# A change to a kernel

A Trainium2 kernel in Tile for eight cores. Each change is traced through the code before it is run; then its result is given, and at the end why.

## The reference

~~~python
import jax, jax.numpy as jnp
from jax import lax
import numpy as np
D_MODEL = 1024
BATCH = 1
SEQ = 1024
DEPTH = 1
ATT_HEAD_DIM = 64
ATT_HEADS = (D_MODEL // 2) // ATT_HEAD_DIM
ATT_W = ATT_HEADS * ATT_HEAD_DIM
IDX_HEADS = 4
IDX_DIM = 64
TOPK_MAX = 256
Q_BLOCK = 128
HG_KDIM = 128
HG_VDIM = 128
HG_HEADS = (D_MODEL // 2) // HG_VDIM
HG_W = HG_HEADS * HG_VDIM
HG_CHUNK = 64
MIX_W = ATT_W + HG_W
D_FF = 4 * D_MODEL
ROPE_THETA = 10000.0
ALPHA = (2.0 * DEPTH) ** 0.25
BETA = (8.0 * DEPTH) ** -0.25
LN_EPS = 1e-5
RMS_EPS = 1e-6
SPLIT_SIZES = (ATT_W, ATT_W, ATT_W,
               IDX_HEADS * IDX_DIM, IDX_DIM, IDX_HEADS,
               HG_HEADS * HG_KDIM, HG_HEADS * HG_KDIM,
               HG_W, HG_W)
N_IN_COLS = sum(SPLIT_SIZES)
kernel_name = "hymba_dsa_hgrn2_deepnorm"
def _split_points():
    pts, acc = [], 0
    for s in SPLIT_SIZES[:-1]:
        acc += s
        pts.append(acc)
    return pts
def layer_norm(x, g, b):
    xf = x.astype(jnp.float32)
    mu = jnp.mean(xf, axis=-1, keepdims=True)
    var = jnp.mean(jnp.square(xf - mu), axis=-1, keepdims=True)
    y = (xf - mu) * lax.rsqrt(var + LN_EPS) * g.astype(jnp.float32) + b.astype(jnp.float32)
    return y.astype(x.dtype)
def rope(x, pos):
    half = x.shape[-1] // 2
    inv = jnp.power(ROPE_THETA, -jnp.arange(half, dtype=jnp.float32) / half)
    ang = pos[:, None] * inv[None, :]
    cos = jnp.cos(ang)[None, :, None, :]
    sin = jnp.sin(ang)[None, :, None, :]
    xf = x.astype(jnp.float32)
    x1, x2 = xf[..., :half], xf[..., half:]
    return jnp.concatenate([x1 * cos - x2 * sin, x2 * cos + x1 * sin], axis=-1).astype(x.dtype)
def dsa_attention(q, k, v, iq, ik, iw):
    B, S, H, D = q.shape
    topk = min(TOPK_MAX, S // 4)
    n_blocks = S // Q_BLOCK
    kpos = jnp.arange(S, dtype=jnp.int32)
    bidx = jnp.arange(B, dtype=jnp.int32)[:, None, None]
    scale = D ** -0.5
    def block(i):
        start = i * Q_BLOCK
        qb = lax.dynamic_slice_in_dim(q, start, Q_BLOCK, axis=1)
        iqb = lax.dynamic_slice_in_dim(iq, start, Q_BLOCK, axis=1)
        iwb = lax.dynamic_slice_in_dim(iw, start, Q_BLOCK, axis=1)
        qpos = start + jnp.arange(Q_BLOCK, dtype=jnp.int32)
        logits = jnp.einsum('bqhd,bsd->bqhs', iqb, ik).astype(jnp.float32)
        score = jnp.einsum('bqh,bqhs->bqs', iwb.astype(jnp.float32), jax.nn.relu(logits))
        causal = kpos[None, :] <= qpos[:, None]
        score = jnp.where(causal[None], score, -jnp.inf)
        _, idx = lax.top_k(score, topk)
        valid = idx <= qpos[None, :, None]
        ks = k[bidx, idx]
        vs = v[bidx, idx]
        s = jnp.einsum('bqhd,bqkhd->bhqk', qb, ks).astype(jnp.float32) * scale
        s = jnp.where(valid[:, None], s, -jnp.inf)
        p = jax.nn.softmax(s, axis=-1).astype(v.dtype)
        return jnp.einsum('bhqk,bqkhd->bqhd', p, vs)
    out = lax.map(block, jnp.arange(n_blocks, dtype=jnp.int32))
    return out.transpose(1, 0, 2, 3, 4).reshape(B, S, H * D)
def hgrn2(q, f_logit, inp, gate, lb, norm_g):
    B, S, Hh, K = q.shape
    V = inp.shape[-1]
    C = HG_CHUNK
    N = S // C
    f = lb[None, None] + (1.0 - lb[None, None]) * jax.nn.sigmoid(f_logit.astype(jnp.float32))
    logf = jnp.log(f)
    kk = 1.0 - f
    def chunks(a):
        return a.reshape(B, N, C, Hh, a.shape[-1]).transpose(1, 0, 3, 2, 4)
    qc, kc, vc, lc = chunks(q.astype(jnp.float32)), chunks(kk), chunks(inp.astype(jnp.float32)), chunks(logf)
    tri = jnp.arange(C)[:, None] >= jnp.arange(C)[None, :]
    def step(state, xs):
        qh, kh, vh, lh = xs
        b = jnp.cumsum(lh, axis=-2)
        o_inter = jnp.einsum('bhck,bhkv->bhcv', qh * jnp.exp(b), state)
        diff = b[:, :, :, None, :] - b[:, :, None, :, :]
        decay = jnp.exp(jnp.where(tri[None, None, :, :, None], diff, -jnp.inf))
        a = jnp.einsum('bhtk,bhtsk,bhsk->bhts', qh, decay, kh)
        o = o_inter + jnp.einsum('bhts,bhsv->bhtv', a, vh)
        b_last = b[:, :, -1:, :]
        new_state = jnp.exp(b_last[:, :, 0, :])[..., None] * state + \
            jnp.einsum('bhsk,bhsv->bhkv', kh * jnp.exp(b_last - b), vh)
        return new_state, o
    s0 = jnp.zeros((B, Hh, K, V), jnp.float32)
    _, o = lax.scan(step, s0, (qc, kc, vc, lc))
    o = o.transpose(1, 0, 3, 2, 4).reshape(B, S, Hh, V)
    o = o * lax.rsqrt(jnp.mean(jnp.square(o), axis=-1, keepdims=True) + RMS_EPS) * norm_g.astype(jnp.float32)
    o = o * jax.nn.silu(gate.astype(jnp.float32))
    return o.reshape(B, S, Hh * V).astype(inp.dtype)
def setup_float32(seed: int = 0) -> dict:
    key = jax.random.key(0)
    ks = jax.random.split(key, 12)
    f32 = jnp.float32
    x = jax.random.normal(ks[0], (BATCH, SEQ, D_MODEL), f32)
    w_in = jax.random.normal(ks[1], (DEPTH, D_MODEL, N_IN_COLS), f32) * D_MODEL ** -0.5
    w_o = jax.random.normal(ks[2], (DEPTH, MIX_W, D_MODEL), f32) * (MIX_W ** -0.5 * BETA)
    lb_logits = jax.random.normal(ks[3], (DEPTH + 1, HG_HEADS, HG_KDIM), f32) * 0.5
    hg_norm_g = 1.0 + 0.02 * jax.random.normal(ks[4], (DEPTH, HG_HEADS, HG_VDIM), f32)
    ln1_g = 1.0 + 0.02 * jax.random.normal(ks[5], (DEPTH, D_MODEL), f32)
    ln1_b = 0.02 * jax.random.normal(ks[6], (DEPTH, D_MODEL), f32)
    w_up = jax.random.normal(ks[7], (DEPTH, D_MODEL, D_FF), f32) * D_MODEL ** -0.5
    w_down = jax.random.normal(ks[8], (DEPTH, D_FF, D_MODEL), f32) * (D_FF ** -0.5 * BETA)
    ln2_g = 1.0 + 0.02 * jax.random.normal(ks[9], (DEPTH, D_MODEL), f32)
    ln2_b = 0.02 * jax.random.normal(ks[10], (DEPTH, D_MODEL), f32)
    return {"x": x, "w_in": w_in, "w_o": w_o, "lb_logits": lb_logits, "hg_norm_g": hg_norm_g,
            "ln1_g": ln1_g, "ln1_b": ln1_b, "w_up": w_up, "w_down": w_down,
            "ln2_g": ln2_g, "ln2_b": ln2_b}
def reference_float32(x, w_in, w_o, lb_logits, hg_norm_g, ln1_g, ln1_b, w_up, w_down, ln2_g, ln2_b):
    B, S, _ = x.shape
    pos = jnp.arange(S, dtype=jnp.float32)
    lower_bounds = jnp.cumsum(jax.nn.softmax(lb_logits.astype(jnp.float32), axis=0), axis=0)
    idx_w_scale = (IDX_HEADS ** -0.5) * (IDX_DIM ** -0.5)
    for l in range(DEPTH):
        proj = x @ w_in[l]
        q, k, v, iq, ik, iw, hq, hf, hi, hg = jnp.split(proj, _split_points(), axis=-1)
        q = rope(q.reshape(B, S, ATT_HEADS, ATT_HEAD_DIM), pos)
        k = rope(k.reshape(B, S, ATT_HEADS, ATT_HEAD_DIM), pos)
        v = v.reshape(B, S, ATT_HEADS, ATT_HEAD_DIM)
        iq = rope(iq.reshape(B, S, IDX_HEADS, IDX_DIM), pos)
        ik = rope(ik.reshape(B, S, 1, IDX_DIM), pos)[:, :, 0, :]
        att = dsa_attention(q, k, v, iq, ik, iw * idx_w_scale)
        hgo = hgrn2(hq.reshape(B, S, HG_HEADS, HG_KDIM),
                    hf.reshape(B, S, HG_HEADS, HG_KDIM),
                    hi.reshape(B, S, HG_HEADS, HG_VDIM),
                    hg.reshape(B, S, HG_HEADS, HG_VDIM),
                    lower_bounds[l], hg_norm_g[l])
        mix = jnp.concatenate([att, hgo], axis=-1) @ w_o[l]
        x = layer_norm(ALPHA * x + mix, ln1_g[l], ln1_b[l])
        h = jnp.square(jax.nn.relu(x @ w_up[l])) @ w_down[l]
        x = layer_norm(ALPHA * x + h, ln2_g[l], ln2_b[l])
    return x
_drawn_inputs = setup_float32
def setup_float32(seed=0):
    import zlib
    import numpy as np
    out = dict(_drawn_inputs(seed))
    spreads = {}
    factors = {}
    for name, (base, spread) in spreads.items():
        noise = np.random.default_rng([zlib.crc32(name.encode()), seed]).standard_normal(out[name].shape)
        drawn = base * np.exp(spread * noise) if base else spread * noise
        out[name] = __import__('jax').numpy.asarray(drawn.astype(out[name].dtype))
    for name, factor in factors.items():
        out[name] = (out[name] * factor).astype(out[name].dtype)
    return out
def setup_inputs():
    return {k: jnp.asarray(v).astype(jnp.bfloat16) for k, v in setup_float32(0).items()}
def reference(**inputs):
    out = reference_float32(**{k: v.astype(jnp.float32) for k, v in inputs.items()})
    return jax.tree.map(lambda v: v.astype(jnp.bfloat16), out)
~~~

## The kernel

This version passes the check below. Parts that the changes do not touch are left out, as marked.

~~~python
import numpy as np
from ml_dtypes import bfloat16 as BFN
import concourse.bass as bass
from concourse import mybir
from concourse.alu_op_type import AluOpType as alu
from concourse.kernels.custom_comms.operand import DstId, remote_transfer
from concourse.libnrt import (
    TRN2_NUM_CORES_PER_NODE as NODE,
    PhysicalAddress,
    get_dma_mask_from_physical,
    logical_to_physical_core_id,
)
AF = mybir.ActivationFunctionType
BF = mybir.dt.bfloat16
F32 = mybir.dt.float32
AX = mybir.AxisListType
ET = mybir.EngineType
ALL = [list(range(8))]
K1, K2 = 7, 7
SB = float(2.0 ** 100)
W2 = 0.625
ALPHA = float(2.0 ** 0.25)
def input_shard_spec():
    return {"x": (None, ("core_a", "core_b", "hbm"), None)}
def _engines(mask):
    return bin(mask).count("1")
def _to_rank0(arm):
    phys_of = [logical_to_physical_core_id(lg, arm.node_id_4 & 1, trn_type="TRN2") for lg in range(NODE)]
    me = phys_of.index(arm.pa.phys)
    first = me - me % 8
    dst = phys_of[first]
    masks = [get_dma_mask_from_physical(phys_of[first + r], dst) for r in range(8)]
    pa = PhysicalAddress.from_phys(dst)
    return me % 8, masks[me % 8], DstId(rid=pa.rid, pnc=pa.pnc), [_engines(m) for m in masks]
# ... lines 35 to 52 left out
def kernel(tc, ins, outs):
    nc = tc.nc
    V, A, P, T, S = nc.vector, nc.scalar, nc.gpsimd, nc.tensor, nc.sync
# ... lines 56 to 64 left out
    with tc.sbuf_pool(name="wts", bufs=1) as wp, tc.sbuf_pool(name="act", bufs=1) as sp, \
            tc.sbuf_pool(name="rot", bufs=2) as rp, tc.sbuf_pool(name="prb", bufs=3) as ap, \
            tc.tile_pool(name="psb", bufs=2, space=bass.MemoryType.PSUM) as pb, \
            tc.tile_pool(name="psm", bufs=2, space=bass.MemoryType.PSUM) as pm, \
            tc.tile_pool(name="pst", bufs=2, space=bass.MemoryType.PSUM) as pt, \
            tc.manual_schedule(engines={ET.PE, ET.Activation, ET.DVE, ET.Pool, ET.SP}):
        def sync_dep(a, b, why):
            tc.add_manual_dep(a.ins, b.ins.name,
                              mybir.DependencyInfo(mybir.DependencyClass.Sync, mybir.DependencyReason.DATA), reason=why)
        def wload(name, tag, c0, n=512):
            wt = wp.tile([128, 8, n], BF, name=name, tag=tag)
            d = S.dma_start(out=wt[:], in_=w_in[:, :, c0:c0 + n])
            return wt, d
        ik_all = sp.tile([128, 8, 128], BF, name="ik_all", tag="key")
        ik_cc = tc.collective(replica_groups=ALL, shared_outs=[ik_all[:]], sems=1)
        cc = ik_cc.__enter__()
        x_sb = sp.tile([128, 1024], BF, name="x_sb")
        A.dma_start(out=x_sb[:], in_=ins["x"][0])
        idb = sp.tile([128, 128], BF, name="idb")
        A.dma_start(out=idb[:], in_=id_d[:, :])
        w_idx = wp.tile([128, 8, 324], BF, name="w_idx", tag="w_idx")
        A.dma_start(out=w_idx[:], in_=w_in[:, :, 1536:1860])
        pid = S.partition_id()
        A.preload_act_table_set("natural_log_exp_and_others")
        tab = sp.tile([128, 72 + 2 * (K1 + K2)], F32, name="tab")
        S.dma_start(out=tab[:], in_=tab_d[bass.ds(pid * 128, 128), :])
        sm8 = sp.tile([24, 128], BF, name="sm8")
# ... lines 92 to 96 left out
        ones = sp.tile([128, 1], BF, name="ones")
        P.memset(ones[:], 1.0)
        t0 = sp.tile([128, 3], F32, name="t0")
        P.memset(t0[:, 0:1], 0.5)
        P.memset(t0[:, 1:3], 0.0)
        epsr = sp.tile([128, 3], F32, name="epsr")
# ... lines 103 to 105 left out
        kx = sp.tile([128, 4, 640], BF, name="kx")
        P.memset(kx[:], 0.0)
        om = sp.tile([128, 8], F32, name="om")
        P.tensor_scalar(out=om[:], in0=mcol, scalar1=-1.0, scalar2=1.0, op0=alu.mult, op1=alu.add)
        def transposes(t, src, n, o=0):
            for i in range(n):
                T.transpose(t[:, o + i, :], src[:, i * 128:(i + 1) * 128], idb[:])
        def tps():
            return pt.tile([128, 8, 128], BF, name="tp")
        warm = sp.tile([128, 512], BF, name="warm")
        V.memset(warm[:], 0.0)
        def warmup(n):
            w_ps = pt.tile([128, 512], F32, name="wps", tag="tp")
            for i in range(n):
                T.matmul(w_ps[:], warm[:, 0:128], warm[:], start=(i == 0), stop=(i == n - 1))
# ... lines 121 to 124 left out
        xT = sp.tile([128, 8, 128], BF, name="xT", tag="xT")
        V.tensor_copy(xT[:], xt_ps[:])
        def rope(eng, dst, src, nh, tmp1, tmp2, parts=(0, 1)):
            s4 = src.rearrange("p (h t d) -> p h t d", t=2, d=32)
            a4 = tmp1.rearrange("p (h t d) -> p h t d", t=2, d=32)
            b4 = tmp2.rearrange("p (h t d) -> p h t d", t=2, d=32)
            d4 = dst.rearrange("p (h t d) -> p h t d", t=2, d=32)
            c4 = cos.unsqueeze(1).unsqueeze(1).to_broadcast([128, nh, 2, 32])
            s3 = sin.unsqueeze(1).to_broadcast([128, nh, 32])
            if 0 in parts:
                eng.tensor_tensor(out=a4, in0=s4, in1=c4, op=alu.mult)
            if 1 in parts:
                eng.tensor_tensor(out=b4[:, :, 0, :], in0=s4[:, :, 1, :], in1=s3, op=alu.mult)
                eng.tensor_tensor(out=b4[:, :, 1, :], in0=s4[:, :, 0, :], in1=s3, op=alu.mult)
                eng.tensor_tensor(out=d4[:, :, 0, :], in0=a4[:, :, 0, :], in1=b4[:, :, 0, :], op=alu.subtract)
                eng.tensor_tensor(out=d4[:, :, 1, :], in0=a4[:, :, 1, :], in1=b4[:, :, 1, :], op=alu.add)
        def proj_rows(w, n=512):
            ps = pm.tile([128, 512], F32, name="mm")
            for k in range(8):
                T.matmul(ps[:, 0:n], xT[:, k, :], w[:, k, :], start=(k == 0), stop=(k == 7))
            return ps
        def proj_cols(w):
            ps = pm.tile([128, 512], F32, name="mm")
            for h in range(4):
                for k in range(8):
                    T.matmul(ps[:, h * 128:(h + 1) * 128], w[:, k, h * 128:(h + 1) * 128], xT[:, k, :],
                             start=(k == 0), stop=(k == 7))
            return ps
        def allgather(dst, src, stream=None, before=None):
            with tc.collective(replica_groups=ALL, shared_outs=[dst], sems=1, stream=stream) as cc:
                (recv,) = cc.sems
                if before:
                    before()
                inc = cc.remote_dma_broadcast_einops(dst, src, remote_sem=recv, repeat="R p f -> S p R f")
                cc.wait_inc(recv, inc, acquire=[dst])
        ix_ps = pm.tile([128, 512], F32, name="mm")
        iq_p = pm.tile([128, 512], F32, name="mm")
# ... lines 162 to 165 left out
        ixr = sp.tile([128, 384], BF, name="ixr")
        r1 = sp.tile([128, 320], F32, name="r1", tag="h1")
        r2 = sp.tile([128, 320], F32, name="r2", tag="h2")
        rope(V, ixr[:, 256:320], ix_ps[:, 256:320], 1, r1[:, 256:320], r2[:, 256:320])
        V.tensor_copy(ixr[:, 320:384], ixr[:, 256:320])
        warmup(1)
        it_ps = tps()
        T.transpose(it_ps[:, 2, :], ixr[:, 256:384], idb[:])
        ik_mine = sp.tile([128, 128], BF, name="ik_mine")
        sent = V.tensor_copy(ik_mine[:], it_ps[:, 2, :])
        rope(V, ixr[:, 0:256], iq_p[:, 0:256], 4, r1[:, 0:256], r2[:, 0:256])
        ik_inc = cc.remote_dma_broadcast_einops(ik_all[:], ik_mine[:], remote_sem=cc.sems[0], repeat="R p f -> S p R f")
        cc.wait_inc(cc.sems[0], ik_inc, acquire=[ik_all[:]])
        ik_cc.__exit__(None, None, None)
        kv_all = sp.tile([128, 8, 1024], BF, name="kv_all", tag="kvall")
        dl_all = sp.tile([128, 8, 260], F32, name="dl_all")
# ... lines 182 to 185 left out
        cm = sp.tile([128, 1024], BF, name="cm", tag="cm")
        S.dma_start(out=cm[:], in_=cm_d[bass.ds(pid * 128, 128), :])
        k_ps = pm.tile([128, 512], F32, name="mm")
        def k_proj(ks):
            for k in ks:
                T.matmul(k_ps[:], xT[:, k, :], w_k[:, k, :], start=(k == 0), stop=(k == 7))
        iw = sp.tile([128, 4], F32, name="iw")
        V.tensor_copy(iw[:], ix_ps[:, 320:324])
        warmup(5)
        iq_ps = tps()
        transposes(iq_ps, ixr, 2)
        iqT = sp.tile([128, 2, 128], BF, name="iqT")
        A.copy(iqT[:], iq_ps[:, 0:2, :])
        T.transpose(iq_ps[:, 4, 0:24], sm8[:], idb[0:24, 0:24])
        smT = sp.tile([128, 24], F32, name="smT")
        lb = sp.tile([128, 8], F32, name="lb")
        k_r = sp.tile([128, 512], BF, name="k_r", tag="kqr")
        q1 = sp.tile([128, 512], F32, name="q1", tag="h4")
        q2 = sp.tile([128, 512], F32, name="q2", tag="h5")
        acc = sp.tile([128, 1024], F32, name="acc", tag="acc")
        rls = {}
        def logits(h):
            lg = pb.tile([128, 1024], F32, name="big")
            hs = (h % 2) * 64
            for c in range(2):
                T.matmul(lg[:, c * 512:(c + 1) * 512], iqT[hs:hs + 64, h // 2, :],
                         ik_all[hs:hs + 64, c * 4:(c + 1) * 4, :], start=True, stop=True)
            if h == 1:
                V.tensor_scalar(out=acc[:], in0=lg[:], scalar1=0.0, scalar2=iw[:, 1:2], op0=alu.max, op1=alu.mult)
            else:
                rls[h] = rp.tile([128, 1024], F32, name="rl", tag="rl")
                A.activation(out=rls[h][:], in_=lg[:], func=AF.Relu)
        def accumulate(h):
            V.scalar_tensor_tensor(out=acc[:], in0=rls[h][:], scalar=iw[:, h:h + 1], in1=acc[:], op0=alu.mult, op1=alu.add)
        logits(0)
        logits(1)
        k_proj(range(0, 6))
        V.tensor_copy(smT[:], iq_ps[:, 4, 0:24])
        V.tensor_tensor(out=lb[:, 0:4], in0=smT[:, 4:8], in1=smT[:, 0:4], op=alu.subtract)
        accumulate(0)
        logits(2)
        logits(3)
        k_proj(range(6, 8))
        k_sb = sp.tile([128, 512], F32, name="k_sb", tag="ksb")
        A.activation(out=lb[:, 4:8], in_=lb[:, 0:4], func=AF.Exp)
        V.tensor_scalar(out=lb[:, 4:8], in0=lb[:, 4:8], scalar1=1.0, scalar2=None, op0=alu.add)
        accumulate(2)
        V.reciprocal(out=lb[:, 0:4], in_=lb[:, 4:8])
        A.activation(out=rls[3][:], in_=rls[3][:], func=AF.Copy, scale=iw[:, 3:4])
        A.copy(k_sb[:], k_ps[:])
        rope(P, k_r[:], k_sb[:], 8, q1[:], q2[:])
        st = sp.tile([128, 8], F32, name="st")
        V.tensor_scalar(out=lb[:, 4:8], in0=lb[:, 0:4], scalar1=-1.0, scalar2=1.0, op0=alu.mult, op1=alu.add)
        V.tensor_tensor_reduce(out=acc[:], in0=acc[:], in1=rls[3][:], scale=1.0, scalar=3e38, op0=alu.add, op1=alu.min, accum_out=st[:, 0:1])
        f_ps = proj_cols(w_f)
        kt_ps = tps()
        transposes(kt_ps, k_r, 4)
        w_v, _ = wload("w_v", "u1", 1024)
        misc = sp.tile([128, 640], BF, name="misc")
        S.dma_start(out=misc[:], in_=misc_d[:, :])
# ... lines 246 to 250 left out
        ng = sp.tile([128, 512], BF, name="ng")
        S.dma_start(out=ng[:], in_=ins["hg_norm_g"][0].rearrange("h v -> (h v)").partition_broadcast(128))
        wo_sb = wp.tile([128, 8, 1024], BF, name="wo_sb")
        S.dma_start(out=wo_sb[:, 4:8], in_=w_o[:, 4:8])
        ea = sp.tile([128, 512], F32, name="ea", tag="h1")
        A.activation(out=ea[:], in_=f_ps[:], func=AF.Relu, bias=40.0)
        A.activation(out=ea[:], in_=ea[:], func=AF.Exp, scale=-1.0, bias=40.0)
        l1 = sp.tile([128, 512], F32, name="l1", tag="h2")
        A.activation(out=l1[:], in_=ea[:], func=AF.Ln, bias=1.0)
        l2 = sp.tile([128, 512], F32, name="l2", tag="h3")
        for h in range(4):
            sl = slice(h * 128, (h + 1) * 128)
            A.activation(out=l2[:, sl], in_=ea[:, sl], func=AF.Ln, scale=lb[:, h:h + 1], bias=1.0)
        P.tensor_tensor(out=l2[:], in0=l2[:], in1=l1[:], op=alu.subtract)
        kv_mine = sp.tile([128, 1024], BF, name="kv_mine", tag="kvm")
        hold = {}
        km = sp.tile([128, 512], F32, name="km")
        def make_kv():
            A.copy(kv_mine[:, 0:512].rearrange("p (a b) -> p a b", a=4), kt_ps[:, 0:4, :])
            A.activation(out=km[:], in_=l1[:], func=AF.Exp, scale=-1.0)
            v_ps = proj_rows(w_v)
            A.copy(kv_mine[:, 512:1024], v_ps[:])
            P.tensor_scalar(out=km[:], in0=km[:], scalar1=-1.0, scalar2=1.0, op0=alu.mult, op1=alu.add)
            hq_ps = proj_cols(w_hq)
            hold["hq"] = hq = sp.tile([128, 512], F32, name="hq", tag="h1")
            for h in range(4):
                sl = slice(h * 128, (h + 1) * 128)
                A.activation(out=hq[:, sl], in_=hq_ps[:, sl], func=AF.Copy, scale=lb[:, 4 + h:5 + h])
        make_kv()
        hq = hold["hq"]
        hv = sp.tile([128, 512], BF, name="hv")
        qp_ps = proj_rows(w_q)
        warmup(3)
        hv_ps = proj_rows(w_i)
        q_sb = sp.tile([128, 512], F32, name="q_sb", tag="ksb")
        cc_ = sp.tile([128, 512], F32, name="cc_", tag="h3b")
        edx = wp.tile([128, 1024], F32, name="edx", tag="w_idx")
        cmx, ed = edx[:, 0:512], edx[:, 512:1024]
        dl = sp.tile([128, 260], F32, name="dl")
        qd = sp.tile([128, 512], BF, name="qd")
        qb = sp.tile([128, 512], BF, name="qb")
        q_r = sp.tile([128, 512], BF, name="q_r", tag="kqr")
        qT = sp.tile([128, 4, 128], BF, name="qT")
        atm = sp.tile([128, 512], BF, name="atm")
        gn = sp.tile([128, 512], F32, name="gn", tag="h2")
        def stage_scan():
            V.tensor_tensor_scan(out=cc_[:], data0=reset, data1=l2[:], initial=0.0, op0=alu.mult, op1=alu.add)
            tb = cc_[:].rearrange("p (h b t) -> p h b t", h=4, t=32)[:, :, :, 31]
            rr = sp.tile([128, 4, 5], F32, name="rr")
            P.memset(rr[:, :, 0:1], 0.0)
            P.tensor_scalar(out=cmx[:], in0=cc_[:], scalar1=-80.0, scalar2=None, op0=alu.max)
            A.activation(out=cmx[:], in_=cmx[:], func=AF.Exp, scale=-1.0)
            for b in range(4):
                P.tensor_tensor(out=rr[:, :, b + 1:b + 2], in0=rr[:, :, b:b + 1], in1=tb[:, :, b:b + 1], op=alu.add)
            ee = sp.tile([128, 4, 4, 4], F32, name="ee")
            P.tensor_tensor(out=ee[:], in0=rr[:, :, 1:5].unsqueeze(3).to_broadcast([128, 4, 4, 4]),
# ... lines 307 to 312 left out
            e0 = sp.tile([128, 4, 4], F32, name="e0")
# ... lines 314 to 317 left out
            kf = sp.tile([128, 4, 4, 32], BF, name="kf")
# ... lines 319 to 323 left out
            kfT = sp.tile([128, 4, 128], BF, name="kfT")
            A.copy(kfT[:], kft_ps[:, 0:4, :])
            A.copy(hv[:], hv_ps[:])
            dl_ps = pm.tile([128, 512], F32, name="mm")
# ... lines 328 to 330 left out
            P.tensor_tensor(out=qd[:], in0=hq[:], in1=ed[:], op=alu.mult)
            rope(P, q_r[:], q_sb[:], 8, q1[:], q2[:], (0,))
            dl_inc = kcc.remote_dma_broadcast_einops(dl_all[:], dl[:], remote_sem=kcc.sems[1], repeat="R p f -> S p R f")
            kv_inc = kcc.remote_dma_broadcast_einops(kv_all[:], kv_mine[:], remote_sem=kcc.sems[0], repeat="R p f -> S p R f")
            kcc.wait_inc(kcc.sems[1], dl_inc, acquire=[dl_all[:]])
            kcc.wait_inc(kcc.sems[0], kv_inc, acquire=[kv_all[:]])
            kv_cc.__exit__(None, None, None)
            rope(P, q_r[:], q_sb[:], 8, q1[:], q2[:], (1,))
            seen = sp.tile([1, 16], BF, name="seen")
            S.dma_start(out=seen[:, 8:16], in_=dl_all[0:1, 7, 256:260].bitcast(BF))
            S.dma_start(out=wo_sb[:, 0:4], in_=w_o[:, 0:4])
            g_ps = proj_rows(w_g)
            gsb = sp.tile([128, 512], F32, name="gsb", tag="h1")
            gs = sp.tile([128, 512], F32, name="gs", tag="h3")
            A.copy(gsb[:], g_ps[:])
            A.activation(out=gs[:], in_=g_ps[:], func=AF.Relu, bias=40.0)
            A.activation(out=gs[:], in_=gs[:], func=AF.Exp, scale=-1.0, bias=40.0)
            A.activation(out=gs[:], in_=gs[:], func=AF.Ln, bias=1.0)
            A.activation(out=gs[:], in_=gs[:], func=AF.Exp, scale=-1.0)
            hold["gs"] = gs, gsb
            for i in range(1, 4):
                P.tensor_tensor(out=kx[:, :, i * 128:i * 128 + 32 * i].rearrange("p h (j t) -> p h j t", t=32), in0=kd4[:, :, 0:i, :],
# ... lines 353 to 356 left out
            transposes(qt_ps, q_r, 4)
            A.copy(qT[:], qt_ps[:, 0:4, :])
            at_ps = pm.tile([128, 512], F32, name="mm")
            for h in range(4):
# ... lines 361 to 364 left out
            ats = sp.tile([128, 512], BF, name="ats")
            A.copy(ats[:], at_ps[:])
            stage_state()
            stage_uc((3, 4, 5, 6), (0,))
            P.tensor_tensor(out=atm[:].rearrange("p (h t) -> p h t", h=4), in0=ats[:].rearrange("p (h t) -> p h t", h=4),
                            in1=tri.unsqueeze(1).to_broadcast([128, 4, 128]), op=alu.mult)
            stage_gn()
        def stage_gn():
            gs, gsb = hold["gs"]
            P.tensor_tensor(out=gs[:], in0=gs[:], in1=gsb[:], op=alu.mult)
            P.tensor_tensor(out=gn[:], in0=gs[:], in1=ng[:], op=alu.mult)
        mix = sp.tile([128, 1024], BF, name="mix", tag="kvm")
        mixT = sp.tile([128, 4, 128], BF, name="mixT", tag="xT")
        def stage_state():
            pr = [sp.tile([128, 12, 4], F32, name=f"pr{i}") for i in range(3)]
            for t in pr:
                P.memset(t[:, 8:12, :], 1.0)
            P.tensor_tensor(out=pr[0][:, 0:8], in0=dl_all[:, :, 256:260], in1=mcol.unsqueeze(2).to_broadcast([128, 8, 4]), op=alu.mult)
            P.tensor_tensor(out=pr[0][:, 0:8], in0=pr[0][:, 0:8], in1=om[:].unsqueeze(2).to_broadcast([128, 8, 4]), op=alu.add)
            P.tensor_tensor(out=pr[1][:, 0:8], in0=pr[0][:, 0:8], in1=pr[0][:, 1:9], op=alu.mult)
            P.tensor_tensor(out=pr[2][:, 0:8], in0=pr[1][:, 0:8], in1=pr[1][:, 2:10], op=alu.mult)
            P.tensor_tensor(out=pr[0][:, 0:8], in0=pr[2][:, 0:8], in1=pr[2][:, 4:12], op=alu.mult)
            hold["wsc"] = wsc = pr[1]
            P.tensor_tensor(out=wsc[:, 0:7, :], in0=pr[0][:, 1:8, :], in1=mcol[:, 0:7].unsqueeze(2).to_broadcast([128, 7, 4]), op=alu.mult)
        def stage_uc(pool, act):
            wsc = hold["wsc"]
            for c in range(7):
                src = dl_all[:, c, 0:256].bitcast(BF).rearrange("p (h v) -> p h v", h=4)
                if c in pool:
                    P.tensor_tensor(out=src, in0=src, in1=wsc[:, c, :].unsqueeze(2).to_broadcast([128, 4, 128]), op=alu.mult)
                elif c in act:
                    for h in range(4):
                        A.activation(out=src[:, h, :], in_=src[:, h, :], func=AF.Copy, scale=wsc[:, c, h:h + 1])
        def stage_acc():
            hold["s_ps"] = s_ps = pm.tile([128, 512], F32, name="mm")
            stage_uc((), (1, 2))
            for c in (0, 3, 4, 1, 5, 6, 2):
                T.matmul(s_ps[:], idb[:], dl_all[:, c, 0:256].bitcast(BF), start=(c == 0), stop=(c == 2))
            s_in = sp.tile([128, 512], BF, name="s_in")
            A.copy(s_in[:], s_ps[:])
            qk_mm(1, 1)
            hold["ho"] = ho_ps = pm.tile([128, 512], F32, name="mm")
            for h in range(4):
                sl = slice(h * 128, (h + 1) * 128)
                T.matmul(ho_ps[:, sl], atm[:, sl], hv[:, sl], start=True, stop=False)
                T.matmul(ho_ps[:, sl], qb[:, sl], s_in[:, sl], start=False, stop=True)
        def stage_mask_ho():
            ho_ps = hold["ho"]
            ms = sp.tile([128, 4], F32, name="ms")
            hold["ms"] = ms
            hraw = sp.tile([128, 512], F32, name="hraw", tag="h5")
            A.copy(hraw[:], ho_ps[:])
            jk = sp.tile([128, 512], F32, name="jk", tag="h4")
            P.tensor_tensor(out=jk[:], in0=hraw[:], in1=hraw[:], op=alu.mult)
            hold["j3"] = jk[:].rearrange("p (h v) -> p h v", h=4)
            P.tensor_tensor(out=gn[:], in0=hraw[:], in1=gn[:], op=alu.mult)
        def stage_ho_sum():
            V.tensor_reduce(out=hold["ms"][:], in_=hold["j3"], axis=AX.X, op=alu.add)
        def stage_ho_out():
            ms = hold["ms"]
            A.activation(out=ms[:], in_=ms[:], func=AF.Ln, scale=1.0 / 128, bias=epsr[:, 0:1])
            A.activation(out=ms[:], in_=ms[:], func=AF.Exp, scale=-0.5, bias=epsr[:, 2:3])
            P.tensor_tensor(out=mix[:, 512:1024].rearrange("p (h v) -> p h v", h=4), in0=gn[:].rearrange("p (h v) -> p h v", h=4),
                            in1=ms[:].unsqueeze(2).to_broadcast([128, 4, 128]), op=alu.mult)
        am = sp.tile([128, 1024], F32, name="am", tag="am")
        V.tensor_tensor_reduce(out=am[:], in0=acc[:], in1=cm[:], scale=1.0, scalar=-1e30, op0=alu.add, op1=alu.max, accum_out=st[:, 1:2])
        V.tensor_scalar(out=st[:, 2:3], in0=st[:, 1:2], scalar1=st[:, 0:1], scalar2=1e-18, op0=alu.subtract, op1=alu.max)
        V.tensor_scalar(out=st[:, 3:4], in0=st[:, 2:3], scalar1=1.0 + 2.0 ** -6, scalar2=None, op0=alu.mult)
        V.reciprocal(out=st[:, 4:5], in_=st[:, 3:4])
        key = sp.tile([128, 1024], BF, name="key", tag="key")
        V.tensor_scalar(out=key[:], in0=am[:], scalar1=st[:, 0:1], scalar2=st[:, 4:5], op0=alu.subtract, op1=alu.mult)
        V.tensor_scalar(out=st[:, 5:6], in0=st[:, 0:1], scalar1=st[:, 4:5], scalar2=-1.0, op0=alu.mult, op1=alu.mult)
        junk = sp.tile([128, 1024], BF, name="junk", tag="junk")
        cnt = sp.tile([128, K1 + K2 + 1], F32, name="cnt")
        def stage_am():
            A.activation(out=am[:], in_=am[:], func=AF.Identity, scale=st[:, 4:5], bias=st[:, 5:6])
        fills = {0: stage_scan}
        def bisect(tcur, init, n, base):
            for i in range(base, base + n):
                lohi = rp.tile([128, 2], F32, name="lohi")
                V.tensor_scalar(out=junk[:], in0=key[:], scalar1=tcur, scalar2=init, op0=alu.is_ge, op1=alu.add,
                                accum_out=cnt[:, i:i + 1])
                V.tensor_tensor(out=lohi[:], in0=tab[:, 72 + 2 * i:74 + 2 * i], in1=tcur.to_broadcast([128, 2]), op=alu.add)
                tn = rp.tile([128, 1], F32, name="tn")
                V.scalar_tensor_tensor(out=tn[:], in0=cnt[:, i:i + 1], scalar=lohi[:, 0:1], in1=lohi[:, 1:2], op0=alu.max, op1=alu.min)
                tcur = tn[:]
                if i in fills:
                    fills[i]()
            return tcur
        t1 = bisect(t0[:, 0:1], -255.0, K1, 0)
        cen = sp.tile([128, 1], F32, name="cen")
        V.tensor_scalar(out=cen[:], in0=t1, scalar1=-(2.0 ** -10), scalar2=None, op0=alu.add)
        key = sp.tile([128, 1024], BF, name="key2", tag="key2")
        V.tensor_scalar(out=key[:], in0=am[:], scalar1=cen[:], scalar2=64.0, op0=alu.subtract, op1=alu.mult)
        t3 = bisect(t0[:, 1:2], -255.5, K2, K1)
        wl = W2 / 2.0 ** K2
        st2 = sp.tile([128, 3], F32, name="st2")
        V.tensor_scalar(out=st2[:, 0:1], in0=t3, scalar1=0.5 * wl, scalar2=None, op0=alu.add)
        V.tensor_scalar(out=st2[:, 1:2], in0=t3, scalar1=-0.5 * wl, scalar2=None, op0=alu.add)
        gt = sp.tile([128, 1024], BF, name="gt", tag="key")
        V.tensor_scalar(out=gt[:], in0=key[:], scalar1=st2[:, 0:1], scalar2=None, op0=alu.is_ge, op1=alu.add,
                        accum_out=cnt[:, K1 + K2:K1 + K2 + 1])
        V.tensor_scalar(out=junk[:], in0=key[:], scalar1=st2[:, 1:2], scalar2=None, op0=alu.is_ge)
        V.tensor_scalar(out=st[:, 7:8], in0=cnt[:, K1 + K2:K1 + K2 + 1], scalar1=-256.0, scalar2=None, op0=alu.add)
        cls_ps = pb.tile([128, 1024], F32, name="big")
        for t, first in ((gt, True), (junk, False)):
            for c in range(2):
                T.matmul(cls_ps[:, c * 512:(c + 1) * 512], idb[:], t[:, c * 512:(c + 1) * 512], start=first, stop=not first)
        cls = sp.tile([128, 1024], BF, name="cls", tag="acc")
        A.activation(out=cls[:], in_=cls_ps[:], func=AF.Copy, scale=-1000.0, bias=1000.0)
        cum = sp.tile([128, 1024], BF, name="cum", tag="am")
        V.tensor_tensor_scan(out=cum[:], data0=junk[:], data1=gt[:], initial=st[:, 7:8], op0=alu.add, op1=alu.subtract)
        mb = sp.tile([128, 1024], BF, name="mb")
        V.tensor_tensor(out=mb[:], in0=cum[:], in1=cls[:], op=alu.add)
        V.tensor_scalar(out=mb[:], in0=mb[:], scalar1=0.0, scalar2=-SB, op0=alu.is_gt, op1=alu.mult)
        g2 = sp.tile([128, 2, 1024], BF, name="g2")
        wus, wds = [], []
        slots = [("s3", "u3"), ("u0", "u1"), ("u2", "s0"), ("s1", "s2")]
        def ffn_load(n):
            if n == 4:
                both = sp.tile([128, 8192], BF, name="wx", tag="kvall")
                wu = both[:, 0:4096].rearrange("p (k f) -> p k f", k=8)
                wd = both[:, 4096:8192].rearrange("p (k f) -> p k f", k=4)
            else:
                su, sd = slots[n if n < 4 else n - 5]
                wu = wp.tile([128, 8, 512], BF, name=f"wu{n}", tag=su)[:]
                wd = wp.tile([128, 4, 1024], BF, name=f"wd{n}", tag=sd)[:]
            S.dma_start(out=wu, in_=w_up[:, :, n * 512:(n + 1) * 512])
            S.dma_start(out=wd, in_=w_dn[:, n * 4:(n + 1) * 4])
            wus.append(wu)
            wds.append(wd)
        for n in range(4):
            ffn_load(n)
        nmx = sp.tile([128, 8], F32, name="nmx")
        smx = sp.tile([128, 8], F32, name="smx")
        rs = sp.tile([128, 8], F32, name="rs")
        pks, pts = {}, {}
        y_ps = None
        sts, sns = {}, {}
        def qk_mm(h, dummy=1):
            hs = (h % 2) * 64
            sts[h] = s_ = pb.tile([128, 1024], F32, name="big")
            for i in range(dummy):
                T.matmul(s_[:, 0:512], warm[:, 0:128], warm[:], start=True, stop=True)
            for c in range(2):
                T.matmul(s_[:, c * 512:(c + 1) * 512], qT[hs:hs + 64, h // 2, :],
                         kv_all[hs:hs + 64, c * 4:(c + 1) * 4, (h // 2) * 128:(h // 2 + 1) * 128], start=True, stop=True)
        def qk(h):
            s_ = sts[h]
            sn = rp.tile([128, 1024], F32, name="sn", tag="rl")
            V.tensor_tensor_reduce(out=sn[:], in0=s_[:], in1=mb[:], scale=-0.125, scalar=3e38, op0=alu.add, op1=alu.min,
                                   accum_out=nmx[:, h:h + 1])
            sns[h] = sn
        def softmax(h):
            sn = sns[h]
            p_ = ap.tile([128, 1024], BF, name="p_")
            A.activation(out=p_[:], in_=sn[:], func=AF.Exp, scale=-1.0, bias=nmx[:, h:h + 1], accum_out=smx[:, h:h + 1])
            pks[h] = p_
        ACT_EVAC = (1, 3, 6)
        def ptrans(h):
            tp = tps()
            transposes(tp, pks[h], 8)
            pts[h] = pT = rp.tile([128, 8, 128], BF, name="pT")
            if h in ACT_EVAC:
                A.copy(pT[:], tp[:])
            return tp
        def evac(h, tp):
            if h not in ACT_EVAC:
                V.tensor_copy(pts[h][:], tp[:])
        def pv(h, norm=True):
            for r in range(8):
                T.matmul(o_ps[:, h * 64:(h + 1) * 64], pts[h][:, r, :], kv_all[:, r, 512 + h * 64:512 + (h + 1) * 64],
                         start=(r == 0), stop=(r == 7))
            if norm:
                pv_norm(h)
        def pv_norm(h):
            if h % 2:
                j = h // 2
                V.reciprocal(out=rs[:, h - 1:h + 1], in_=smx[:, h - 1:h + 1])
                V.scalar_tensor_tensor(out=mix[:, j * 128:(j + 1) * 128].rearrange("p (h d) -> p h d", h=2),
                                       in0=o_ps[:, j * 128:(j + 1) * 128].rearrange("p (h d) -> p h d", h=2), scalar=1.0 / ALPHA,
                                       in1=rs[:, h - 1:h + 1].unsqueeze(2).to_broadcast([128, 2, 64]),
                                       op0=alu.mult, op1=alu.mult)
        def wo_k(k):
            return lambda c: wo_sb[:, k, c * 512:(c + 1) * 512]
        mixT_h = sp.tile([128, 4, 128], BF, name="mixT_h", tag="x1T0")
        ys = []
        def mix_t(j):
            T.transpose(mt[:, j, :], mix[:, j * 128:(j + 1) * 128], idb[:])
        def mix_chunk(j, eng):
            mix_t(j)
            if eng is V:
                V.tensor_copy(mixT[:, j, :], mt[:, j, :])
            else:
                A.copy(mixT[:, j, :], mt[:, j, :])
        def y_x(c):
            T.matmul(ys[c][:, 0:512], idb[:], x_sb[:, c * 512:(c + 1) * 512], start=True, stop=False)
        def y_k(c, ks, stop=False):
            for k in ks:
                T.matmul(ys[c][:, 0:512], mixT_h[:, k - 4, :] if k >= 4 else mixT[:, k, :], wo_k(k)(c), start=False, stop=stop)
        def y_new():
            ys.append(pb.tile([128, 1024], F32, name=f"y{len(ys)}", tag="big"))
            y_x(len(ys) - 1)
        qk_mm(0, 3)
        stage_acc()
        o_ps = pm.tile([128, 512], F32, name="mm")
        qk(0)
        softmax(0)
        qk(1)
        qk_mm(2, 0)
        softmax(1)
        stage_mask_ho()
        tp0 = ptrans(0)
        qk_mm(3, 0)
        qk(2)
        evac(0, tp0)
        softmax(2)
        tp1 = ptrans(1)
        qk_mm(4, 0)
        pv(0)
        qk(3)
        stage_ho_sum()
        softmax(3)
        tp2 = ptrans(2)
        qk_mm(5, 0)
        pv(1, False)
        qk(4)
        evac(2, tp2)
        pv_norm(1)
        stage_ho_out()
        softmax(4)
        mt = pm.tile([128, 8, 128], BF, name="mt", tag="mm")
        tp3 = ptrans(3)
        qk_mm(6, 0)
        mix_chunk(0, A)
        pv(2)
        qk(5)
        softmax(5)
        tp4 = ptrans(4)
        qk_mm(7, 0)
        pv(3, False)
        for j in range(4, 8):
            mix_t(j)
        A.copy(mixT_h[:], mt[:, 4:8])
        qk(6)
        evac(4, tp4)
        softmax(6)
        tp5 = ptrans(5)
        y_new()
        y_k(0, (4, 5, 6, 7))
        qk(7)
        pv_norm(3)
        evac(5, tp5)
        pv(4)
        softmax(7)
        tp6 = ptrans(6)
        y_k(0, (0,))
        y_new()
        y_k(1, (4, 5))
        mix_chunk(1, A)
        pv(5)
        y_k(1, (6, 7, 0))
        tp7 = ptrans(7)
        evac(7, tp7)
        mix_chunk(2, A)
        y_k(0, (1,))
        y_k(1, (1,))
        pv(6)
        pv(7)
        for k in (2, 3):
            if k == 3:
                mix_chunk(3, V)
            y_k(0, (k,), k == 3)
            y_k(1, (k,), k == 3)
        ffn_load(4)
        for n in range(5, 8):
# ... lines 641 to 643 left out
        def ln_stats(ps):
            bst = rp.tile([128, 4, 6], F32, name="bst")
            for c in range(4):
                V.bn_stats(out=bst[:, c, :], in_=ps[c // 2][:, c % 2 * 256:(c % 2 + 1) * 256])
            mv = rp.tile([128, 4], F32, name="mv")
            V.bn_aggr(out=mv[:, 0:2], in_=bst[:])
            V.tensor_scalar(out=mv[:, 3:4], in0=mv[:, 0:1], scalar1=-1.0, scalar2=None, op0=alu.mult)
            A.activation(out=mv[:, 2:3], in_=mv[:, 1:2], func=AF.Ln, bias=epsr[:, 1:2])
            A.activation(out=mv[:, 2:3], in_=mv[:, 2:3], func=AF.Exp, scale=-0.5)
            return mv
        mv1 = ln_stats(ys)
        warmup(10)
        z1 = [sp.tile([128, 512], BF, name=f"z1{c}", tag=f"z{c}") for c in range(2)]
        V.tensor_scalar(out=z1[1][:], in0=ys[1][:, 0:512], scalar1=mv1[:, 0:1], scalar2=mv1[:, 2:3], op0=alu.subtract, op1=alu.mult)
        A.activation(out=mv1[:, 3:4], in_=mv1[:, 3:4], func=AF.Copy, scale=mv1[:, 2:3])
        A.activation(out=z1[0][:], in_=ys[0][:, 0:512], func=AF.Identity, scale=mv1[:, 2:3], bias=mv1[:, 3:4])
        x1Ts = []
        for c in (1, 0):
            zt_ps = tps()
            transposes(zt_ps, z1[c], 4)
            xt = sp.tile([128, 4, 128], BF, name=f"x1T{c}", tag=f"x1T{c}")
            for k in range(4):
                g_, b_ = smT[:, 8 + 4 * c + k:9 + 4 * c + k], smT[:, 16 + 4 * c + k:17 + 4 * c + k]
                if c == 0:
                    V.tensor_scalar(out=xt[:, k, :], in0=zt_ps[:, k, :], scalar1=g_, scalar2=b_, op0=alu.mult, op1=alu.add)
                else:
                    A.activation(out=xt[:, k, :], in_=zt_ps[:, k, :], func=AF.Identity, scale=g_, bias=b_)
            x1Ts.insert(0, xt)
        ds = [pb.tile([128, 1024], F32, name="dps", tag="big") for _ in range(2)]
        h2s = {}
        def up(n):
            h_ps = pm.tile([128, 512], F32, name="mm")
            for f in range(4):
                for k in (4, 0, 5, 1, 6, 2, 7, 3):
                    T.matmul(h_ps[:, f * 128:(f + 1) * 128], wus[n][:, k, f * 128:(f + 1) * 128], x1Ts[k // 4][:, k % 4, :],
                             start=(k == 4), stop=(k == 3))
            hr = rp.tile([128, 4, 128], BF, name="hr", tag="hr")
            A.activation(out=hr[:].rearrange("p a b -> p (a b)"), in_=h_ps[:], func=AF.Relu, scale=float(ALPHA ** -0.5))
            h2 = rp.tile([128, 4, 128], BF, name="h2")
            V.tensor_tensor(out=h2[:], in0=hr[:], in1=hr[:], op=alu.mult)
            h2s[n] = h2
        def down(n):
            if n < 7:
                for f in range(4):
                    for c in range(2):
                        T.matmul(ds[c][:, 0:512], h2s[n][:, f, :], wds[n][:, f, c * 512:(c + 1) * 512],
                                 start=(n == 0 and f == 0), stop=False)
            else:
                for c, o, w in ((0, 0, 512), (1, 0, 256), (1, 256, 256)):
                    for f in range(4):
                        T.matmul(ds[c][:, o:o + w], h2s[n][:, f, :], wds[n][:, f, c * 512 + o:c * 512 + o + w],
                                 start=False, stop=(f == 3 and o + w == 512))
# ... lines 696 to 703 left out
        g2r = rp.tile([128, 2], BF, name="g2r")
        V.tensor_copy(g2r[:], g2[:, :, 0])
        mv2 = ln_stats(ds)
        yo = sp.tile([128, 1024], BF, name="yo", tag="junk")
        z2 = sp.tile([128, 512], F32, name="z2", tag="h1")
        zc = sp.tile([128, 512], BF, name="zc", tag="h2")
        A.activation(out=zc[:], in_=ds[0][:, 0:512], func=AF.Identity, bias=mv2[:, 3:4])
        V.scalar_tensor_tensor(out=z2[:], in0=ds[1][:, 0:512], scalar=mv2[:, 0:1], in1=g2[:, 0, 512:1024], op0=alu.subtract, op1=alu.mult)
        V.scalar_tensor_tensor(out=yo[:, 512:1024], in0=z2[:], scalar=mv2[:, 2:3], in1=g2[:, 1, 512:1024], op0=alu.mult, op1=alu.add)
        V.scalar_tensor_tensor(out=zc[:], in0=zc[:], scalar=mv2[:, 2:3], in1=g2[:, 0, 0:512], op0=alu.mult, op1=alu.mult)
        V.tensor_tensor(out=yo[:, 0:512], in0=zc[:], in1=g2[:, 1, 0:512], op=alu.add)
        y_all = sp.tile([128, 7, 1024], BF, name="y_all", tag="kvall")
# ... lines 716 to 740 left out
~~~

## The check

Each version is built for the chip and then run in the instruction-level simulator with its race detector on. The run must end, and the outputs must be finite and agree with the reference within bounds. A version can fail by a data race, a semaphore race, a deadlock, NaN or inf, wrong values, a read of memory that it has not written, or a refusal by the build. The simulator fills memory that was never written with NaN and refuses most reads of bytes that still belong to an earlier tile. Tile gives a tile its slot at its first write; tiles of one tag take their slots in the order in which the code first writes them, while other ready work may be reordered; a deadlock over slots is found when the kernel is built.

## Change 1, to the kernel above

~~~diff
--- before.py
+++ after.py
@@ -203,6 +203,7 @@
         q1 = sp.tile([128, 512], F32, name="q1", tag="h4")
         q2 = sp.tile([128, 512], F32, name="q2", tag="h5")
         acc = sp.tile([128, 1024], F32, name="acc", tag="acc")
+        rl3 = sp.tile([128, 1024], F32, name="rl3", tag="am")
         rls = {}
         def logits(h):
             lg = pb.tile([128, 1024], F32, name="big")
@@ -212,6 +213,8 @@
                          ik_all[hs:hs + 64, c * 4:(c + 1) * 4, :], start=True, stop=True)
             if h == 1:
                 V.tensor_scalar(out=acc[:], in0=lg[:], scalar1=0.0, scalar2=iw[:, 1:2], op0=alu.max, op1=alu.mult)
+            elif h == 3:
+                V.tensor_scalar(out=rl3[:], in0=lg[:], scalar1=0.0, scalar2=iw[:, 3:4], op0=alu.max, op1=alu.mult)
             else:
                 rls[h] = rp.tile([128, 1024], F32, name="rl", tag="rl")
                 A.activation(out=rls[h][:], in_=lg[:], func=AF.Relu)
@@ -219,24 +222,22 @@
             V.scalar_tensor_tensor(out=acc[:], in0=rls[h][:], scalar=iw[:, h:h + 1], in1=acc[:], op0=alu.mult, op1=alu.add)
         logits(0)
         logits(1)
-        k_proj(range(0, 6))
+        k_proj(range(0, 4))
         V.tensor_copy(smT[:], iq_ps[:, 4, 0:24])
         V.tensor_tensor(out=lb[:, 0:4], in0=smT[:, 4:8], in1=smT[:, 0:4], op=alu.subtract)
         accumulate(0)
         logits(2)
         logits(3)
-        k_proj(range(6, 8))
+        k_proj(range(4, 8))
         k_sb = sp.tile([128, 512], F32, name="k_sb", tag="ksb")
-        A.activation(out=lb[:, 4:8], in_=lb[:, 0:4], func=AF.Exp)
-        V.tensor_scalar(out=lb[:, 4:8], in0=lb[:, 4:8], scalar1=1.0, scalar2=None, op0=alu.add)
-        accumulate(2)
-        V.reciprocal(out=lb[:, 0:4], in_=lb[:, 4:8])
-        A.activation(out=rls[3][:], in_=rls[3][:], func=AF.Copy, scale=iw[:, 3:4])
         A.copy(k_sb[:], k_ps[:])
         rope(P, k_r[:], k_sb[:], 8, q1[:], q2[:])
+        A.activation(out=lb[:, 4:8], in_=lb[:, 0:4], func=AF.Exp)
+        accumulate(2)
+        V.tensor_scalar(out=lb[:, 4:8], in0=lb[:, 4:8], scalar1=1.0, scalar2=None, op0=alu.add)
         st = sp.tile([128, 8], F32, name="st")
-        V.tensor_scalar(out=lb[:, 4:8], in0=lb[:, 0:4], scalar1=-1.0, scalar2=1.0, op0=alu.mult, op1=alu.add)
-        V.tensor_tensor_reduce(out=acc[:], in0=acc[:], in1=rls[3][:], scale=1.0, scalar=3e38, op0=alu.add, op1=alu.min, accum_out=st[:, 0:1])
+        V.tensor_tensor_reduce(out=acc[:], in0=acc[:], in1=rl3[:], scale=1.0, scalar=3e38, op0=alu.add, op1=alu.min, accum_out=st[:, 0:1])
+        V.reciprocal(out=lb[:, 0:4], in_=lb[:, 4:8])
         f_ps = proj_cols(w_f)
         kt_ps = tps()
         transposes(kt_ps, k_r, 4)
@@ -396,13 +397,13 @@
                     for h in range(4):
                         A.activation(out=src[:, h, :], in_=src[:, h, :], func=AF.Copy, scale=wsc[:, c, h:h + 1])
         def stage_acc():
-            hold["s_ps"] = s_ps = pm.tile([128, 512], F32, name="mm")
-            stage_uc((), (1, 2))
+            s_ps = pm.tile([128, 512], F32, name="mm")
             for c in (0, 3, 4, 1, 5, 6, 2):
                 T.matmul(s_ps[:], idb[:], dl_all[:, c, 0:256].bitcast(BF), start=(c == 0), stop=(c == 2))
-            s_in = sp.tile([128, 512], BF, name="s_in")
+            hold["s_in"] = s_in = sp.tile([128, 512], BF, name="s_in")
             A.copy(s_in[:], s_ps[:])
-            qk_mm(1, 1)
+        def stage_ho():
+            s_in = hold["s_in"]
             hold["ho"] = ho_ps = pm.tile([128, 512], F32, name="mm")
             for h in range(4):
                 sl = slice(h * 128, (h + 1) * 128)
@@ -428,6 +429,7 @@
                             in1=ms[:].unsqueeze(2).to_broadcast([128, 4, 128]), op=alu.mult)
         am = sp.tile([128, 1024], F32, name="am", tag="am")
         V.tensor_tensor_reduce(out=am[:], in0=acc[:], in1=cm[:], scale=1.0, scalar=-1e30, op0=alu.add, op1=alu.max, accum_out=st[:, 1:2])
+        V.tensor_scalar(out=lb[:, 4:8], in0=lb[:, 0:4], scalar1=-1.0, scalar2=1.0, op0=alu.mult, op1=alu.add)
         V.tensor_scalar(out=st[:, 2:3], in0=st[:, 1:2], scalar1=st[:, 0:1], scalar2=1e-18, op0=alu.subtract, op1=alu.max)
         V.tensor_scalar(out=st[:, 3:4], in0=st[:, 2:3], scalar1=1.0 + 2.0 ** -6, scalar2=None, op0=alu.mult)
         V.reciprocal(out=st[:, 4:5], in_=st[:, 3:4])
@@ -549,31 +551,30 @@
             return lambda c: wo_sb[:, k, c * 512:(c + 1) * 512]
         mixT_h = sp.tile([128, 4, 128], BF, name="mixT_h", tag="x1T0")
         ys = []
-        def mix_t(j):
-            T.transpose(mt[:, j, :], mix[:, j * 128:(j + 1) * 128], idb[:])
         def mix_chunk(j, eng):
-            mix_t(j)
+            t = o_ps[:, j * 128:(j + 1) * 128].bitcast(BF)[:, 0:128]
+            T.transpose(t, mix[:, j * 128:(j + 1) * 128], idb[:])
             if eng is V:
-                V.tensor_copy(mixT[:, j, :], mt[:, j, :])
+                V.tensor_copy(mixT[:, j, :], t)
             else:
-                A.copy(mixT[:, j, :], mt[:, j, :])
+                A.copy(mixT[:, j, :], t)
         def y_x(c):
             T.matmul(ys[c][:, 0:512], idb[:], x_sb[:, c * 512:(c + 1) * 512], start=True, stop=False)
         def y_k(c, ks, stop=False):
             for k in ks:
                 T.matmul(ys[c][:, 0:512], mixT_h[:, k - 4, :] if k >= 4 else mixT[:, k, :], wo_k(k)(c), start=False, stop=stop)
-        def y_new():
-            ys.append(pb.tile([128, 1024], F32, name=f"y{len(ys)}", tag="big"))
-            y_x(len(ys) - 1)
         qk_mm(0, 3)
-        stage_acc()
-        o_ps = pm.tile([128, 512], F32, name="mm")
+        qk_mm(1, 0)
+        stage_uc((), (1, 2))
         qk(0)
         softmax(0)
+        stage_acc()
+        qk_mm(2, 0)
         qk(1)
-        qk_mm(2, 0)
+        stage_ho()
         softmax(1)
         stage_mask_ho()
+        o_ps = pm.tile([128, 512], F32, name="mm")
         tp0 = ptrans(0)
         qk_mm(3, 0)
         qk(2)
@@ -585,6 +586,8 @@
         qk(3)
         stage_ho_sum()
         softmax(3)
+        ys.append(pm.tile([128, 512], F32, name="y0", tag="mm"))
+        y_x(0)
         tp2 = ptrans(2)
         qk_mm(5, 0)
         pv(1, False)
@@ -593,37 +596,37 @@
         pv_norm(1)
         stage_ho_out()
         softmax(4)
-        mt = pm.tile([128, 8, 128], BF, name="mt", tag="mm")
         tp3 = ptrans(3)
         qk_mm(6, 0)
         mix_chunk(0, A)
         pv(2)
         qk(5)
+        mh = o_ps[:, 256:512].bitcast(BF)
+        for j in range(4):
+            T.transpose(mh[:, j * 128:(j + 1) * 128], mix[:, 512 + j * 128:640 + j * 128], idb[:])
+        A.copy(mixT_h[:].rearrange("p a b -> p (a b)"), mh)
         softmax(5)
         tp4 = ptrans(4)
         qk_mm(7, 0)
+        y_k(0, (4, 5))
         pv(3, False)
-        for j in range(4, 8):
-            mix_t(j)
-        A.copy(mixT_h[:], mt[:, 4:8])
+        y_k(0, (6, 7, 0))
         qk(6)
         evac(4, tp4)
         softmax(6)
         tp5 = ptrans(5)
-        y_new()
-        y_k(0, (4, 5, 6, 7))
+        ys.append(pb.tile([128, 1024], F32, name="y1", tag="big"))
+        y_x(1)
+        y_k(1, (4, 5, 6))
         qk(7)
         pv_norm(3)
         evac(5, tp5)
         pv(4)
         softmax(7)
+        mix_chunk(1, A)
         tp6 = ptrans(6)
-        y_k(0, (0,))
-        y_new()
-        y_k(1, (4, 5))
-        mix_chunk(1, A)
         pv(5)
-        y_k(1, (6, 7, 0))
+        y_k(1, (7, 0))
         tp7 = ptrans(7)
         evac(7, tp7)
         mix_chunk(2, A)
~~~

### Trace

1. The diff, hunk by hunk.
- Hunk 1 adds `rl3`, [128,1024] F32, pool `sp`, tag `am`.
- Hunk 2 gives `logits(3)` a Vector path from `lg` into `rl3`.
- Hunk 3 splits `k_proj` 4+4, drops the Copy on `rls[3]`, reorders the `lb` chain, and removes the line `lb[:, 4:8] = 1 - lb[:, 0:4]` from its place before `f_ps`.
- Hunk 4 splits `stage_acc` into `stage_acc` and `stage_ho`, taking `stage_uc` and `qk_mm(1)` out.
- Hunk 5 puts the removed `lb` line after the reduce that writes `am`.
- Hunk 6 drops `mt` and lets `mix_chunk` transpose into `o_ps`; it reorders the opening of the attention pipeline and moves `o_ps` later.
- Hunk 7 makes `y0` a `pm` tile of tag `mm`.
- Hunk 8 transposes the four upper mix chunks into `o_ps[:, 256:512]`, makes `y1` a `big` tile and spreads `y_k`.

2. Does `rl3` collide with `am`? Both are 4096 bytes per partition on one slot. `rl3` is written by the Vector `tensor_scalar` in `logits(3)` and last read by `V.tensor_tensor_reduce(out=acc[:], in0=acc[:], in1=rl3[:] ...)`. The first write of `am` is a later Vector instruction whose input is `acc`, the result of that reduce. The order `rl3`, `am`, `cum` is consistent. The value is max(lg,0)*iw3, with `iw` written before. One input from PSUM and one pointer scalar in SBUF are legal for Vector. The tag `rl` now goes rl0, rl2, sn0, sn1 on two slots, each read before its successor.

3. Is `k_ps` still whole? `range(0, 4)` gives k=0..3 with start at 0, and `range(4, 8)` gives 4..7 with stop at 7. The bank is its own, so the `logits` matmuls in between clear no bits of it. `A.copy(k_sb[:], k_ps[:])` follows in the code.

4. The `lb` chain. Vector writes `lb[:, 0:4]` = s1 - s0. Scalar writes `lb[:, 4:8]` = exp of that. Vector adds 1, giving 1 + e. `V.reciprocal(out=lb[:, 0:4], in_=lb[:, 4:8])` gives lb = 1/(1+e). All these come before the `l2` loop that takes `scale=lb[:, h:h + 1]`, so columns 0:4 are right for it. Columns 4:8 now still hold 1 + e.

5. Who reads columns 4:8, and when? In `make_kv`: `A.activation(out=hq[:, sl], in_=hq_ps[:, sl], func=AF.Copy, scale=lb[:, 4 + h:5 + h])`. The call `make_kv()` stands directly after its definition, before `hv`, `qp_ps`, `stage_scan` and all the stage definitions. The relocated line stands after `am = sp.tile(...)` and its reduce, which is further down. Could the call be delayed through `fills`? No: `fills = {0: stage_scan}`, and `make_kv` is called outright. Dependencies come from the traced order, so the read of 4:8 pairs with the last earlier write, `scalar1=1.0 ... op0=alu.add`. The relocated write becomes a write-after-read and must wait for the `hq` reads. No race arises, but the old value is consumed on every schedule.

6. Size of that error. The key is 1 - f = (1 - lb)(1 - sigmoid); `km` holds only 1 - sigmoid, and the factor 1 - lb is carried by `hq`. Now `hq` carries 1 + e = 1/lb. The ratio per key dimension is 1/(lb(1-lb)) = 2 + 2cosh(d), with d the difference of two logits of spread 0.5, so spread near 0.7. It is 4 at d=0, about 5.1 at |d|=1 and about 8.7 at |d|=1.9. Does the RMS norm remove it? Only the common factor: `ms` is taken over the 128 value columns after the sum over key dimensions, so a factor varying by roughly 15 to 20 percent over those dimensions changes the direction of the output. The HGRN half of `mix` is then off by about that share. That half reaches the first layer norm at about 0.25 against a residual of 1.19, so the output is off by about 3 percent in the mean and more at its peaks. That is finite and several times bf16 rounding, though the normalisation weakens it and the bounds are not stated.

7. Pipeline opening: is there a cycle? Big slots run cls, s0, s1, s2: `qk_mm(1, 0)` waits for the read of `cls_ps`, and `qk_mm(2, 0)` for `qk(0)`. Scalar runs `stage_uc`, softmax(0), the `s_in` copy, softmax(1), then `hraw`. The PE runs s0, s1, the `s_ps` sum, s2, then `ho`. `qk(0)` needs s0 and `mb` only; `ho` needs `s_in`. Every wait points backwards.

8. `pm` slots run s_ps, ho, o_ps, y0. `o_ps` is first written in `pv(0)`, after `s_in` has its own copy; `y0` is first written in `y_x(0)`, after the `hraw` copy and after `pv(0)`. `h_ps` comes after both. On `big`, y1 follows s7 and waits for `qk(6)`; ds0 and ds1 follow s7 and y1. `ln_stats` uses columns 0..511 only, which fits the smaller `y0`.

9. Do transposes in the `o_ps` bank break open sums? The Trainium skill's PSUM page says a 2-byte transpose clears the bank's written bits but not data outside its output. Each `pv(h)` runs its eight matmuls without a break on the PE, with start at r=0, so no group is open when a transpose is issued. `mix_chunk(0)` writes words 0..63 after `pv_norm(1)` read 0..127, because its input is that result. The upper four fill 256..511 while only heads 0..2 (0..191) exist; `pv(4)` rewrites 256 after the copy to `mixT_h`, a tracked write-after-read. `mix_chunk(1)` writes 128..191 after `pv_norm(3)`; chunks 2 and 3 follow their own norms. Runs are 128 even elements on word boundaries, so the paired writes land properly. Same-bank accesses by two engines are serialised by Tile within the tensor.

10. `y_k` sums: y0 takes 4,5 then 6,7,0 then 1,2,3; y1 takes 4,5,6 then 7,0 then 1,2,3. Each starts with `y_x`, and every `mixT` chunk is copied before its use. `mix[:, 512 + j * 128:640 + j * 128]` spans 128 columns, written by `stage_ho_out` earlier.

11. Left-out lines, parts of `stage_scan` and the loads included, show no write of `lb` and are not guessed at. The new PSUM sharing closes through steps 8 and 9. The certain fault is step 5: `hq` takes 1 + e in place of 1 - lb, on every schedule, with no race and no NaN. The forecast is wrong values; the remaining doubt is whether the bounds are loose enough to admit the weakened error.

Verdict before the run: it gives wrong values (chance of passing: 12 in 100).

### Result

The version gave wrong values.

~~~text
AssertionError: relative error 5.711826e-02 > 2e-2
assert 0.05711826066552282 < 0.02
~~~

## Trying a fix

Step 5 found this fault. The message's relative error 5.711826e-02 against 2e-2 is what `hq` scaled by 1 + e instead of 1 - lb leaves. The complement must return between the reciprocal and `make_kv()`; the traced order supplies its input there.

~~~diff
--- before.py
+++ after.py
@@ -239,4 +239,5 @@
         V.tensor_tensor_reduce(out=acc[:], in0=acc[:], in1=rl3[:], scale=1.0, scalar=3e38, op0=alu.add, op1=alu.min, accum_out=st[:, 0:1])
         V.reciprocal(out=lb[:, 0:4], in_=lb[:, 4:8])
+        V.tensor_scalar(out=lb[:, 4:8], in0=lb[:, 0:4], scalar1=-1.0, scalar2=1.0, op0=alu.mult, op1=alu.add)
         f_ps = proj_cols(w_f)
         kt_ps = tps()
@@ -430,5 +431,4 @@
         am = sp.tile([128, 1024], F32, name="am", tag="am")
         V.tensor_tensor_reduce(out=am[:], in0=acc[:], in1=cm[:], scale=1.0, scalar=-1e30, op0=alu.add, op1=alu.max, accum_out=st[:, 1:2])
-        V.tensor_scalar(out=lb[:, 4:8], in0=lb[:, 0:4], scalar1=-1.0, scalar2=1.0, op0=alu.mult, op1=alu.add)
         V.tensor_scalar(out=st[:, 2:3], in0=st[:, 1:2], scalar1=st[:, 0:1], scalar2=1e-18, op0=alu.subtract, op1=alu.max)
         V.tensor_scalar(out=st[:, 3:4], in0=st[:, 2:3], scalar1=1.0 + 2.0 ** -6, scalar2=None, op0=alu.mult)
~~~

The four `hq` activations now pair with the write of 1 - lb, and the `l2` loop still reads columns 0:4 unchanged. No tile, slot or wait on another engine's later work is added. A second numeric fault in the shared `o_ps` bank could have hidden behind this error, but the transposes stand between closed sums and each `y_k` list covers 0 to 7 once, so a pass is likely. Chance of passing: 91 in 100.

The patched version passed the check.

The run confirms that restoring 1 - lb ahead of `make_kv()` is enough for the printed bound; it gives no new error figure, and the patched version was not run on a chip. The patch cures the fault. It gives up only the late place of that one line and keeps the rest of the change. Any place after the reciprocal and before the call `make_kv()` would serve, such as directly above that call.

## Why change 1 failed

The rule comes from the code: a read takes the last write traced before it, and a function's reads are traced where it is called. Before the change, 1 - lb was formed ahead of `f_ps = proj_cols(w_f)`, and so ahead of `make_kv()`; that place was the whole protection, since a late write merely waits for the reads. A chip would compute the same wrong scale (not run).

The trace in hindsight. The forecast was right. Step 5 decided it, and the patched version bears it out.

Step 6 has one false number: "about 8.7 at |d|=1.9". Since cosh(1.9) is about 3.418, the value is about 8.84. Its other ratios hold: 4 at 0 and about 5.09 at 1. Its "about 3 percent" was an estimate; the reported error is of that order, and the bound that the step did not have is 2e-2.

Steps 7 to 10, on slots and the `o_ps` sharing, agree with the patched version passing with those lines unchanged. Step 11 left unseen lines aside.

To carry over. When a line that overwrites columns of a small reused tile is moved, find every read of those columns, including reads inside a function at the place of its call, and check which write each read now follows.
